# A change to a kernel

A Trainium2 kernel in raw Bass. Each change is traced through the code before it is run; then its result is given, and at the end why.

## The inputs

From the reference program:

~~~python
D_MODEL = 1024
BATCH = 1
SEQ = 1024
DEPTH = 2
DEC_BATCH = 8
DEC_SEQ = 1
PAST_LEN = 4096
PAGE_SIZE = 128
HEAD_DIM = 64
A_WIDTH = D_MODEL // 2
CONV_W = 3
B_HEADS = (D_MODEL // 2) // HEAD_DIM
B_KV_HEADS = 2
SWA_WINDOW = 128
C_WIDTH = D_MODEL // 2
POOL_WINDOWS = (2, 4, 8, 16)
POOL_GROUPS = len(POOL_WINDOWS)
POOL_GC = C_WIDTH // POOL_GROUPS
POOL_PAD = max(POOL_WINDOWS) - 1
D_HEADS = (D_MODEL // 2) // HEAD_DIM
DIL_PATTERNS = ((128, 1), (512, 4), (2048, 16))
DIL_MAX_WINDOW = max(w for w, _ in DIL_PATTERNS)
MEM_LEN = 256
CA_HEADS = 4
CA_HEAD_DIM = D_MODEL // CA_HEADS
FFN_HIDDEN = -(-8 * D_MODEL // (3 * 256)) * 256
N_EVEN = (DEPTH + 1) // 2
N_ODD = DEPTH // 2
EVEN_IN = 3 * A_WIDTH + (B_HEADS + 2 * B_KV_HEADS) * HEAD_DIM
EVEN_SPLITS = (A_WIDTH, 2 * A_WIDTH, 3 * A_WIDTH, 3 * A_WIDTH + B_HEADS * HEAD_DIM,
               3 * A_WIDTH + (B_HEADS + B_KV_HEADS) * HEAD_DIM)
EVEN_MIX = A_WIDTH + B_HEADS * HEAD_DIM
RMS_EPS = 1e-6
~~~

The reference program's inputs, by name, type and shape:

~~~text
x_prompt: float32 [1, 1024, 1024]
x_sample: float32 [8, 1, 1024]
mem_prompt: float32 [1, 256, 1024]
cache_conv: float32 [1, 8, 2, 512]
cache_swa_k: float32 [1, 8, 128, 2, 64]
cache_swa_v: float32 [1, 8, 128, 2, 64]
state_pool: float32 [1, 8, 15, 512]
cache_dil_k: float32 [1, 8, 2048, 8, 64]
cache_dil_v: float32 [1, 8, 2048, 8, 64]
cache_mem_k: float32 [2, 8, 256, 4, 256]
cache_mem_v: float32 [2, 8, 256, 4, 256]
norm_mix: float32 [2, 1024]
norm_ca: float32 [2, 1024]
norm_mem: float32 [2, 1024]
norm_ffn: float32 [2, 1024]
norm_final: float32 [1024]
w_in_even: float32 [1, 1024, 2304]
conv_w: float32 [1, 3, 512]
sinks: float32 [1, 8]
w_out_even: float32 [1, 1024, 1024]
w_in_odd: float32 [1, 1024, 2048]
pool_w: float32 [1, 4, 128, 128]
pool_scale: float32 [1, 512]
w_out_odd: float32 [1, 1024, 1024]
w_ca_q: float32 [2, 1024, 1024]
w_ca_kv: float32 [2, 1024, 2048]
w_ca_o: float32 [2, 1024, 1024]
w_ffn_in: float32 [2, 1024, 5632]
w_ffn_out: float32 [2, 2816, 1024]
~~~

## The kernel

This version passes the check below. Parts that the changes do not touch are left out, as marked.

~~~python
from contextlib import ExitStack
import numpy as np
import concourse.bass as bass
from concourse import mybir
F32 = mybir.dt.float32
F32R = mybir.dt.float32r
ALU = mybir.AluOpType
ACT = mybir.ActivationFunctionType
AX_X = mybir.AxisListType.X
P = 128
D = 1024
SEQ = 1024
BATCH_S = 8
TOK = SEQ + BATCH_S
# ... lines 15 to 17 left out
MEM = 256
FFN = 2816
FFN_STEPS = FFN // 256
HEAD = 64
PAIRS = 4
CA_HEADS = 4
# ... lines 24 to 28 left out
DILATIONS = ((128, 1), (512, 4), (2048, 16))
QB = SEQ // P
GAINS = ["mix0", "mix1", "ca0", "ca1", "mem0", "mem1", "ffn0", "ffn1", "final"]
STASH = 22
# ... lines 33 to 37 left out
def tile_plan(name):
# ... lines 39 to 51 left out
    if name == "att1":
        return three("dve") * 6
# ... lines 54 to 60 stand in the diff
def phases():
    out = []
# ... lines 63 to 99 left out
def at(event, phase, turn=0, k=0):
    base = CREDIT.get(event, 0)
    for name, turns, _, events in PHASES:
        per = events.get(event, 0)
        if name == phase:
            return turn * per + (base + k)
        base += turns * per
    raise KeyError(phase)
# ... lines 108 to 120 left out
    before = [j for j in range(p - 1, -1, -1) if plan[j][0] == bank]
# ... lines 122 to 136 left out
def pipeline(kind, emptying=False):
    n = len(JOBS[kind])
    for job in scoring(kind)[:SAMPLE_AT[kind] + 1]:
# ... lines 140 to 152 stand in the diff
        return max(0, qb - 1), min(2, qb + 1)
    if kind == "dil":
        return 0, qb + 1
    return 0, MEM // P
def heads_view(buf, kind, job, rows=P):
# ... lines 158 to 161 left out
def slot_value(layer, crossing, turn, part=0):
    base, per = (0, 1) if layer == 0 else (8, 1) if crossing else (4, 2)
    return turn * (16 * per) + 16 * (base + part + 1)
def stored_before(layer, crossing, turn, part=0):
# ... lines 166 to 176 left out
def program(nc, dram):
    ctx = ExitStack()
    with ctx:
        cursor = [16512]
        def place(name, shape, dt=F32, offset=None):
            size = -(-int(np.prod(shape[1:])) * 4 // 32) * 32
            if offset is None:
                offset = cursor[0]
                cursor[0] += size
            assert offset + size <= 229344, (name, offset + size)
            return nc.alloc_sbuf_tensor_at(name, shape, dt, offset=offset)
# ... lines 188 to 194 left out
        ident = place("ident", [P, P])
# ... lines 196 to 198 left out
        bias = place("bias", [P, 4])
        den = place("den", [P, 4])
# ... lines 201 to 208 stand in the diff
            at_, out = start or region, []
            for name, shape, dt in items:
                places[name] = at_
                out.append(place(name, shape, dt, offset=at_))
                at_ += -(-int(np.prod(shape[1:])) * 4 // 32) * 32
            return out
# ... lines 215 to 234 stand in the diff
            ("pool_b", [P, POOL_PAD + SEQ], F32), ("pool_d", [P, 2, TOK], F32),
            ("pool_hist", [P, 4, BATCH_S, POOL_PAD], F32), ("pool_w", [P, 4, P], F32), ("pool_rcp", [P, 4, 16], F32),
            ("pool_gain", [P, 4], F32), ("pool_s", [P, 2, BATCH_S], F32))
        g_hi, g_lo, mem_hi, mem_lo, ptc, qdc = over(
# ... lines 239 to 241 left out
        mem_raw = over(("mem_raw", [P, CH, MEM], F32), start=places["mem_lo"])[0]
        mem_sum = over(("mem_sum", [P, MEM], F32), start=places["ptc"])[0]
# ... lines 244 to 252 stand in the diff
            ("sq_all", [P, CH, TOK], F32))
        lin3 = ctx.enter_context(nc.psum_tensor("linear", [P, 3 * 512], F32))
        lin = [lin3[:, 512 * i:512 * i + 512] for i in range(3)]
        ps_s = ctx.enter_context(nc.psum_tensor("ps_scores", [P, 1024], F32))
        ps_t = ctx.enter_context(nc.psum_tensor("ps_turned", [P, 1024], F32))
        ps_o = ctx.enter_context(nc.psum_tensor("ps_mixed", [P, 512], F32))
# ... lines 259 to 262 left out
        sem = {n: ctx.enter_context(nc.semaphore(n)) for n in names}
# ... lines 264 to 280 left out
        def _(sp):
            sp.dma_start(gains[:], dram["gains"]).then_inc(loads["consts"], 16)
            sp.dma_start(ident[:], dram["ident"]).then_inc(loads["consts"], 16)
# ... lines 284 to 310 left out
        def _(pe):
            def past_waits():
                pe.sem_inc(gate_sem["pe"], 1)
# ... lines 314 to 322 left out
            def passes(out, slot, terms, unit_first=False, ready=None):
                n = len(terms)
                for k, (cols, hi, lo) in enumerate(terms):
                    if ready and ready(k) is not None:
                        pe.wait_ge(sem["lo_ready"], ready(k))
                    for j, (w, a) in enumerate(((w_hi, hi), (w_hi, lo), (w_lo, hi))):
                        mm = pe.matmul(out, w[:, slot, cols], a, start=(k == 0 and j == 0), stop=(k == n - 1 and j == 2))
                        if unit_first and k == 0 and j == 0:
                            mm.then_inc(sem["unit_started"], 1)
                mm.then_inc(sem["tile_done"], 1)
# ... lines 333 to 345 left out
            def turn_values(phase, turn, k, v, n, new):
                pe.wait_ge(sem[n[0]], n[1])
                pe.wait_ge(sem["mixed_out"], at("mixed_out", *new))
# ... lines 349 to 355 stand in the diff
                for what, job in pipeline(kind):
                    s, t = jobs_before + order_s(kind, job), jobs_before + order_t(job, n)
                    if what == "S":
                        pe.wait_ge(sem[freed], at(freed, phase, turn, jobs_before + max(order_s(kind, job) - 1, 0)))
# ... lines 360 to 362 left out
                        sc = score_banks[order_s(kind, job) % 2]
                        if job == "sample":
                            pe.wait_ge(sem["q_spread"], at("q_spread", phase, turn, part + 1))
                            if slots is not None:
# ... lines 367 to 381 stand in the diff
                                               start=(c == 0), stop=(c == 1))
                        else:
                            kb, nb = key_blocks(kind, job)
                            qb, heads = JOBS[kind][job]
                            for u, h in enumerate(heads):
                                r, at_ = HEAD * h, 512 * u
                                for o in range(0, nb * P, 512):
                                    w = min(512, nb * P - o)
                                    mm = pe.matmul(sc[:, at_ + o:at_ + o + w], q[r:r + HEAD, P * qb:P * qb + P],
                                                   k[r:r + HEAD, P * kb + o:P * kb + o + w], start=True, stop=True)
                        mm.then_inc(sem["scored"], 1)
                        if job == "sample" and turn_v:
                            turn_v()
                    elif what == "T":
# ... lines 396 to 417 stand in the diff
                        if job == "sample":
                            if slots is not None:
# ... lines 420 to 436 stand in the diff
                                    mm = pe.matmul(ps_o[:, P * c:P * c + P], vnat[:, m, P * c:P * c + P],
                                                   pt[:, P * m:P * m + P], start=(m == 0), stop=(m == 1))
                        else:
                            kb, nb = key_blocks(kind, job)
                            for u, h in enumerate(JOBS[kind][job][1]):
                                r = HEAD * h
                                for m in range(nb):
                                    o = STRIDE[kind] * u + P * m
                                    mm = pe.matmul(ps_o[r:r + HEAD, 0:P], vnat[:, kb + m, r:r + HEAD],
                                                   pt[:, o:o + P], start=(m == 0), stop=(m == nb - 1))
                        mm.then_inc(sem["mixed"], 1)
# ... lines 448 to 453 left out
            def cross(l):
# ... lines 455 to 457 left out
                pe.matmul(ps_o[:, 0:MEM], ones[:], mem_sum[:], start=True, stop=True).then_inc(sem["mem_summed"], 1)
                enter(ph)
                pe.wait_ge(sem["mem_lo"], at("mem_lo", f"norm_ca{l}", 0, 2))
                with pe.Fori(0, CA_HEADS) as i:
                    p = unit(ph, i, 0, 0, [(0, MEM)], mem_hi, mem_lo)
                    p = unit(ph, i, 1, p, TILES, g_hi, g_lo, chunk_ready(f"out{l}"))
                    for u in (2, 3):
                        p = unit(ph, i, u, p, [(0, MEM)], mem_hi, mem_lo)
                    p = unit(ph, i, 4, p, TILES, g_hi, g_lo)
# ... lines 467 to 472 stand in the diff
                                                  ident[:])
                        mm.then_inc(sem["v_turned"], 1)
# ... lines 475 to 481 stand in the diff
                ph = f"ffn{l}"
                sums_after(f"caout{l}")
# ... lines 484 to 511 left out
            pe.wait_ge(loads["att0"], ATT0_LOADS)
            with pe.Fori(0, PAIRS) as i:
                p = 0
# ... lines 515 to 521 stand in the diff
            linear_out("caout0", g_hi, g_lo, "casplit0")
            ffn(0)
            enter("pool1")
# ... lines 525 to 542 left out
            with pe.Fori(0, PAIRS // 2) as i:
                p = 0
                for part in range(2):
                    for u in range(3):
                        p = unit("att1", i, 3 * part + u, p, TILES, h_hi, h_lo)
# ... lines 548 to 554 stand in the diff
                              slots=slot_value(1, 0, i, part))
            linear_out("out1", h_hi, h_lo, "split1")
# ... lines 557 to 561 left out
        def _(act):
            def past_waits():
                act.sem_inc(gate_sem["act"], 1)
            def copy(out, in_, **kw):
                return act.activation(out, in_, ACT.Copy, **kw)
# ... lines 567 to 571 left out
            def follow(source, turn, k, n, a, b, sq=None):
# ... lines 573 to 577 left out
                past_waits()
                act.activation(sq_banks[k % 2][:, 0:b - a] if sq is None else sq, flat(xs), ACT.Square
                               ).then_inc(sem["squared"], 1)
                if hi is not None:
                    copy(flat(hi[:, n, a:b]), flat(xs), scale=gain).then_inc(sem["hi_ready"], 1)
# ... lines 583 to 587 left out
            def split(phase, mix, before, hi):
                act.wait_ge(sem["mixed_out"], at("mixed_out", phase))
                act.wait_ge(sem["freed_dve"], at("freed_dve", phase))
                act.wait_ge(sem["tile_done"], at("tile_done", phase))
                for t, (a, b) in enumerate(TILES):
                    for q in range(4):
                        c = slice(2 * q, 2 * q + 2)
                        copy(hi[:, c, a:b], mix[:, c, a:b]).then_inc(sem["hi_ready"], 1)
                act.wait_ge(sem["lo_ready"], at("lo_ready", phase, 0, 12))
            def values_in(vnat, vnew, phase, turn, k):
# ... lines 598 to 609 stand in the diff
                    if what == "S":
                        act.wait_ge(sem["biased"], at("biased", phase, turn, s + 1))
# ... lines 612 to 618 stand in the diff
                                dst = ps[:, :]
                            else:
# ... lines 621 to 623 left out
                            if kind == "swa":
                                sc = 2 if job == "sample" else h
                                act.activation(sink_exp[0:m, c:c + 1], sink8[0:m, sc:sc + 1], ACT.Exp, scale=scale,
                                               bias=bias[0:m, c:c + 1])
                            mm = act.activation(dst, src, ACT.Exp, scale=scale, bias=bias[0:m, c:c + 1],
                                                accum_out=den[0:m, c:c + 1])
                        mm.then_inc(sem["exped"], 1)
# ... lines 631 to 633 left out
                        if job == "sample" and turned_v:
                            turned_v()
# ... lines 636 to 658 stand in the diff
                            mm = copy(mix[r:r_end, bass.ds(chunk, 1), P * qb:P * qb + P],
                                      ps_o[r:r_end, 0:P].rearrange("p (a n) -> p a n", a=1))
                        mm.then_inc(sem["mixed_out"], 1)
            def cross(l):
                ph = f"cross{l}"
                with act.Fori(0, CA_HEADS) as i:
# ... lines 665 to 668 left out
                    act.dma_start(dram["mem_k"][l, bass.ds(i, 1)].rearrange("a p c n -> p (a c) n"), kc[:]).then_inc(stored["k"], 16)
                    act.wait_ge(sem["freed_dve"], at("freed_dve", ph, i, 10))
                    act.dma_start(dram["mem_v"][l, bass.ds(i, 1)].rearrange("a p c n -> p (a c) n"), vc[:]).then_inc(stored["v"], 16)
                    def values_turned():
# ... lines 673 to 679 stand in the diff
                follow_out(f"caout{l}")
                roots(f"norm_ffn{l}")
            def ffn(l):
                ph = f"ffn{l}"
                def step(i):
                    for c in range(2):
# ... lines 686 to 688 left out
                        for t, (a, b) in enumerate(TILES):
                            act.wait_ge(sem["hid_done"], at("hid_done", ph, i, 3 * c + t + 1))
                            copy(hid_hi[:, c, a:b], hid[:, a:b]).then_inc(sem["hid_hi"], 1)
# ... lines 692 to 705 left out
            for t, (a, b) in enumerate(TILES):
# ... lines 707 to 716 left out
                if t == 1:
                    for dst, name in ((ks0, "swa_k"), (vs0, "swa_v"), (stash, "stash"), (mask0, "mask0"), (smask0, "smask0")):
                        act.dma_start(dst[:], dram[name]).then_inc(loads["att0"], 16)
# ... lines 720 to 723 left out
            act.dma_start(dram["swa_k_out"], k0[:, SEQ - P:TOK]).then_inc(stored["k"], 16)
            act.dma_start(dram["swa_v_out"], v0[:, SEQ - P:TOK]).then_inc(stored["v"], 16)
            values_in(vnat0, vnew0, "kv0", 0, 0)
            with act.Fori(0, PAIRS) as i:
# ... lines 728 to 734 stand in the diff
                act.dma_start(mem_raw[:], dram["mem"]).then_inc(loads[f"mem{l}"], 16)
                split(f"split{l}", mix, f"att{l}", h_hi)
                act.wait_ge(loads[f"mem{l}"], 16)
# ... lines 738 to 742 left out
                for half in range(2):
                    for c in range(4 * half, 4 * half + 4):
                        mm = copy(mem_hi[:, c, :], mem_raw[:, c, :], scale=gains[:, g, c:c + 1])
                    mm.then_inc(sem["mem_hi"], 1)
# ... lines 747 to 753 left out
                act.activation(mem_rs[:], ps_o[:, 0:MEM], ACT.Sqrt, bias=eps[:, 0:1], scale=1.0 / D).then_inc(sem["mem_rooted"], 1)
# ... lines 755 to 766 left out
            for g in range(4):
                act.wait_ge(sem["freed_dve"], at("freed_dve", "pool1", 0, 3 * g + 3))
                act.dma_start(dram["pool_out"][g], pool_u[:, SEQ:POOL_PAD + TOK]).then_inc(stored["u"], 16)
# ... lines 770 to 774 left out
            act.dma_start(mask1[:], dram["mask1"]).then_inc(loads["att1"], 16)
            act.dma_start(smask1[:], dram["smask1"]).then_inc(loads["att1"], 16)
            with act.Fori(0, PAIRS // 2) as i:
                for part in range(2):
                    act.dma_start(kv_slot1[:, :], dram["dil_k"][bass.ds(2 * i + part, 1)].rearrange("a p n -> p (a n)")
                                  ).then_inc(loads["k_slot"], 16)
                    act.wait_ge(sem["freed_dve"], at("freed_dve", "att1", i, 9 * part + 9))
                    act.dma_start(dram["dil_k_out"][bass.ds(2 * i + part, 1)].rearrange("a p n -> p (a n)"), k1[:, :]
# ... lines 783 to 789 stand in the diff
            cross(1)
            ffn(1)
            for t, (a, b) in enumerate(TILES):
                for half in range(2):
                    act.wait_ge(sem["answered"], at("answered", "norm_final", 0, 2 * t + half + 1))
# ... lines 795 to 801 left out
        def _(dve):
            steps = [0]
            def past_waits():
                dve.sem_inc(gate_sem["dve"], 1)
# ... lines 806 to 809 left out
            def add_square(source, turn, k, a, b, sq=None, order=None, chain=3):
# ... lines 811 to 814 left out
                past_waits()
                dve.tensor_tensor(rs[:, a:b], sq_banks[k % 2][:, 0:b - a] if sq is None else sq, rs[:, a:b], ALU.add
                                  ).then_inc(sem["added"], 1)
            def low_part(source, turn, k, n, a, b):
                g, hi, lo = INTO[source]
                dve.wait_ge(sem["hi_ready"], at("hi_ready", source, turn, k + 1))
                past_waits()
# ... lines 822 to 828 left out
            def split(phase, mix, hi, lo):
# ... lines 830 to 849 left out
                            low_part(phase, i, p, n, a, b)
            def attention(phase, turn, kind, p, ps, mask, smask, part=0):
# ... lines 852 to 858 stand in the diff
                    if job == "sample":
                        return ps[:, :]
# ... lines 861 to 867 stand in the diff
                    if kind == "mem":
                        dve.tensor_reduce(peak[0:m, 2 * o:2 * o + 1], sc[0:m, 0:MEM], AX_X, ALU.max).then_inc(sem["peaked"], 1)
                    else:
                        dve.wait_ge(sem["turned"], at("turned", phase, turn, before + (0 if job == "sample" else max(0, job - RING[kind] + 1))))
                        past_waits()
# ... lines 873 to 884 left out
                    dve.wait_ge(sem["peaked"], at("peaked", phase, turn, s + 1))
                    c = slice(2 * o, 2 * o + len(heads))
# ... lines 887 to 893 stand in the diff
                    total = den
                    if kind == "swa":
# ... lines 896 to 913 left out
                    normalise(last)
                normalise(jobs[-1])
            def spread(q, qd, ph, turn, part, at_freed):
                dve.wait_ge(sem["freed_dve"], at_freed)
                past_waits()
                cols = qd[:, :, :].rearrange("p b n -> p (b n)")
                dve.tensor_copy(cols[0:HEAD, 0:P:18], q[0:HEAD, SEQ:TOK])
                dve.tensor_copy(cols[HEAD:P, 1:P:18], q[HEAD:P, SEQ:TOK]).then_inc(sem["q_spread"], 1)
            def cross(l):
                ph = f"cross{l}"
                dve.wait_ge(sem["tile_done"], at("tile_done", ph, 0, 1))
                dve.memset(qdc[:], 0.0).then_inc(dve_step, 1)
                dve.wait_ge(dve_step, CROSS_STEP[l])
                with dve.Fori(0, CA_HEADS) as i:
# ... lines 928 to 937 left out
                    past_waits()
                    for c in range(2):
                        op = dve.tensor_copy(qdc[:, c, :, :].rearrange("p b n -> p (b n)")[:, 0:64:9], qc[:, c, SEQ:TOK])
                    op.then_inc(sem["q_spread"], 1)
# ... lines 942 to 947 left out
            def ffn(l):
# ... lines 949 to 975 left out
                def squares(k, o, chain):
                    half, t, n = order[k]
                    a, b = TILES[t]
                    add_square(source, 0, k, a, b, sq=sq_all[:, 4 * half + n, a:b], order=o, chain=chain)
                def low(k):
                    half, t, n = order[k]
# ... lines 982 to 1017 left out
            with dve.Fori(0, PAIRS) as i:
                def step(k):
                    dve.wait_ge(dve_step, i * DVE_PER_TURN + (DVE_BASE + k))
                dve.tensor_copy(cur[:], stash[:, bass.ds(i, 1), :].rearrange("p a n -> p (a n)")).then_inc(dve_step, 1)
# ... lines 1022 to 1030 left out
                for t, (a, b) in enumerate(TILES):
                    dve.wait_ge(sem["freed_dve"], at("freed_dve", "att0", i, 3 + t + 1))
                    empty("att0", i, 6 + t, conv_u[:, 2 + a:2 + b], cgate[:, a:b])
                dve.wait_ge(sem["freed_dve"], at("freed_dve", "att0", i, 9))
                past = lambda r: cur[:, 3 + 8 * r:11 + 8 * r]
                dve.tensor_scalar(conv_t[:, 0:SEQ], conv_u[:, 0:SEQ], cur[:, 0:1], None, ALU.mult)
                dve.tensor_scalar(conv_t[:, SEQ:TOK], past(0), cur[:, 0:1], None, ALU.mult).then_inc(dve_step, 1)
# ... lines 1038 to 1045 left out
                dve.tensor_tensor(conv_t[:, :], conv_t[:, :], rs[:, :], ALU.mult).then_inc(dve_step, 1)
                step(6)
                for t, (a, b) in enumerate(TILES):
                    empty("att0", i, 9 + t, flat(mix0[:, bass.ds(i, 1), a:b]), conv_t[:, a:b])
                attention("att0", i, "swa", p0, ps0, mask0, smask0)
            def out_and_memory(l, mix):
                ph = f"norm_ca{l}"
                zero(ph)
                split(f"split{l}", mix, h_hi, h_lo)
                g = GAINS.index(f"mem{l}")
                for half, dst in enumerate((mem_sum[:], mem_half[:])):
                    dve.wait_ge(sem["mem_squared"], at("mem_squared", ph, 0, half + 1))
                    dve.tensor_reduce(dst, ps_s[:, :].rearrange("p (c n) -> p n c", c=4), AX_X, ALU.add
                                      ).then_inc(sem["mem_added"], 1)
                    dve.wait_ge(sem["mem_hi"], at("mem_hi", ph, 0, half + 1))
# ... lines 1061 to 1131 left out
def unit_list(i):
# ... lines 1133 to 1138 left out
    for l in range(2):
        if l == 0:
            w = i["w_in_even"][0]
            b0, c0, x0, q0, k0, v0 = 0, 512, 1024, 1536, 2048, 2176
# ... lines 1143 to 1160 left out
        for s in range(FFN_STEPS):
            for n in (2 * s, 2 * s + 1):
                units += [block(wi, n), block(wi[:, FFN:], n)]
            rows = wo[256 * s:256 * s + 256].reshape(2, P, 2, 512)
# ... lines 1165 to 1167 left out
def masks():
    def table(f, width):
        delta = (width - P) + np.arange(P)[:, None] - np.arange(width)[None, :]
        return f(delta).astype(np.float32)
    def window(delta):
        return np.where((delta >= 0) & (delta <= P), 0.0, NEG)
# ... lines 1174 to 1182 stand in the diff
    xs = np.concatenate([i["x_prompt"][0], i["x_sample"][:, 0]])
    out["x"] = fm(xs.T.reshape(CH, P, TOK).transpose(1, 0, 2))
    out["mem"] = fm(i["mem_prompt"][0].T.reshape(CH, P, MEM).transpose(1, 0, 2))
    g = np.stack([i["norm_mix"][0], i["norm_mix"][1], i["norm_ca"][0], i["norm_ca"][1], i["norm_mem"][0],
# ... lines 1187 to 1193 stand in the diff
    out["swa_v"] = fm(i["cache_swa_v"][0].transpose(1, 0, 2, 3).reshape(P, BATCH_S, 1, P))
    stash = np.zeros((P, PAIRS, STASH), np.float32)
    stash[:, :, 0:3] = i["conv_w"][0].reshape(CONV_W, PAIRS, P).transpose(2, 1, 0)
# ... lines 1197 to 1203 stand in the diff
    out["pool_w"] = fm(i["pool_w"][0].transpose(1, 0, 2))
    rcp = 1.0 / np.minimum(np.arange(16)[None, :] + 1, np.array(POOL_WINDOWS)[:, None])
    out["pool_rcp"] = fm(np.broadcast_to(rcp.astype(np.float32), (P, 4, 16)))
    out["pool_gain"] = fm(i["pool_scale"][0].reshape(4, P).T)
    rows = np.concatenate([2048 - w + d * np.arange(P) for w, d in DILATIONS])
# ... lines 1209 to 1220 left out
def kernel(**inputs):
# ... lines 1222 to 1233 left out
    swa = {n: o[f"swa_{n}_out"].T.reshape(P + BATCH_S, 2, HEAD) for n in "kv"}
    dil = {n: o[f"dil_{n}_out"].transpose(2, 0, 1).reshape(TOK, 8, HEAD) for n in "kv"}
    mem = {n: o[f"mem_{n}"].transpose(0, 4, 1, 3, 2).reshape(2, 1, MEM, CA_HEADS, 2 * P) for n in "kv"}
# ... lines 1237 to 1244 left out
~~~

## The check

Each version is built for the chip and then run in the instruction-level simulator with its race detector on. The run must end, and the outputs must be finite and agree with the reference within bounds. A version can fail by a data race, a semaphore race, a deadlock, NaN or inf, wrong values, a read of memory that it has not written, or a refusal by the build. The simulator fills memory that was never written with NaN and refuses most reads of bytes that still belong to an earlier tile.

## Change 1, to the kernel above

~~~diff
--- before.py
+++ after.py
@@ -54,7 +54,7 @@
     return []
 def job_events(n):
     return {e: n for e in ("scored", "peaked", "biased", "exped", "inverted", "normed", "turned", "turned_in",
-                           "mixed", "mixed_out")}
+                           "mixed", "mixed_out")} | {"drawn": 1, "redrawn": 1}
 PER_TILE = {"squared": 1, "added": 1, "hi_ready": 1, "lo_ready": 1}
 PER_NORM = {"zeroed": 1, "summed": 3, "rooted": 3, "rsqrted": 3}
 MEM_NORM = {"mem_squared": 2, "mem_added": 3, "mem_summed": 1, "mem_rooted": 1, "mem_rsqrted": 1, "mem_hi": 2, "mem_lo": 2}
@@ -140,13 +140,15 @@
         yield "S", job
     for s in range(SAMPLE_AT[kind], n + 3):
         step = [("S", s)] if s < n else []
+        if s == n + 1:
+            yield from (("V", n - 2), ("T", "sample"), ("V", "sample"), ("T", n - 1))
+            continue
         step = [(w, j) for w, j in (("V", s - 3), ("T", s - 2)) if 0 <= j < n] + step if emptying else \
             step + [(w, j) for w, j in (("V", s - 3), ("T", s - 2)) if 0 <= j < n]
         yield from step
-    yield "T", "sample"
-    yield "V", "sample"
+    yield "R", "sample"
 def order_t(job, n):
-    return n if job == "sample" else job
+    return n - 1 if job == "sample" else n if job == n - 1 else job
 def key_blocks(kind, job):
     qb = JOBS[kind][job][0]
     if kind == "swa":
@@ -201,8 +203,8 @@
         sink_exp = place("sink_exp", [P, 4])
         inv = place("inv", [P, 4])
         rs = place("rs", [P, TOK])
-        token_mask = place("token_mask", [16, BATCH_S])
-        sel = {kind: place(f"new_{kind}", [16, BATCH_S]) for kind in ("swa", "dil")}
+        token_mask = place("token_mask", [P, BATCH_S])
+        sel = {kind: place(f"new_{kind}", [P, BATCH_S]) for kind in ("swa", "dil")}
         region = cursor[0]
         places = {}
         def over(*items, start=None):
@@ -215,20 +217,20 @@
         def over_h(*items):
             assert sum(-(-int(np.prod(shape[1:])) * 4 // 32) * 32 for _, shape, _ in items) <= 2 * CH * TOK * 4
             return over(*items, start=h_place)
-        (mix0, q0, k0, v0, vnat0, vnew0, qd0, ps0, smask0, mask0, ks0, vs0, conv_u, cgate, conv_t, stash,
+        (mix0, q0, k0, v0, vnat0, vnew0, qd0, ps0, smask0, drawn0, mask0, ks0, vs0, conv_u, cgate, conv_t, stash,
          cur, sink8, rs2) = over(
             ("mix0", [P, CH, TOK], F32), ("q0", [P, TOK], F32), ("k0", [P, TOK], F32), ("v0", [P, TOK], F32),
             ("vnat0", [P, QB, P], F32), ("vnew0", [BATCH_S, P], F32), ("qd0", [P, BATCH_S, 16], F32),
-            ("ps0", [16, 129], F32), ("smask0", [16, 129], F32),
+            ("ps0", [P, 129], F32), ("smask0", [P, 129], F32), ("drawn0", [P, 256], F32),
             ("mask0", [P, 256], F32), ("ks0", [P, BATCH_S, 128], F32), ("vs0", [P, BATCH_S, 1, P], F32),
             ("conv_u", [P, 2 + TOK], F32), ("cgate", [P, TOK], F32), ("conv_t", [P, TOK], F32),
             ("stash", [P, PAIRS, STASH], F32), ("cur", [P, STASH], F32), ("sink8", [P, 3], F32),
             ("rs2", [P, TOK], F32))
         p0, pt0 = over(("p0", [P, 3, 512], F32), ("pt0", [P, 512], F32), start=places["cgate"])
-        (mix1, q1, k1, v1, vnat1, vnew1, qd1, p1, pt1, ps1, smask1, mask1, kv_slot1) = over(
+        (mix1, q1, k1, v1, vnat1, vnew1, qd1, p1, pt1, ps1, smask1, drawn1, mask1, kv_slot1) = over(
             ("mix1", [P, CH, TOK], F32), ("q1", [P, TOK], F32), ("k1", [P, TOK], F32), ("v1", [P, TOK], F32),
             ("vnat1", [P, QB, P], F32), ("vnew1", [BATCH_S, P], F32), ("qd1", [P, BATCH_S, 16], F32),
-            ("p1", [P, 2, 1024], F32), ("pt1", [P, 1024], F32), ("ps1", [16, 385], F32), ("smask1", [16, 385], F32),
+            ("p1", [P, 2, 1024], F32), ("pt1", [P, 1024], F32), ("ps1", [P, 385], F32), ("smask1", [P, 385], F32), ("drawn1", [P, 256], F32),
             ("mask1", [P, 1024], F32), ("kv_slot1", [P, BATCH_S * 384], F32))
         (_, pool_u, pool_a, pool_b, pool_d, pool_hist, pool_w, pool_rcp, pool_gain, pool_s) = over(
             ("mix1_", [P, CH, TOK], F32), ("pool_u", [P, POOL_PAD + TOK], F32), ("pool_a", [P, POOL_PAD + SEQ], F32),
@@ -244,9 +246,10 @@
         ones = over(("ones", [P, P], F32), start=places["qdc"])[0]
         mixc, kv_slotc, qc, kc, vnatc, p_c, psc, mem_rs = over_h(
             ("mixc", [P, CH, TOK], F32), ("kv_slotc", [P, BATCH_S * 512], F32), ("qc", [P, 2, TOK], F32),
-            ("kc", [P, 2, MEM], F32), ("vnatc", [P, 2, MEM], F32), ("p_c", [P, 2, 256], F32), ("psc", [8, 256], F32),
+            ("kc", [P, 2, MEM], F32), ("vnatc", [P, 2, MEM], F32), ("p_c", [P, 2, 256], F32), ("psc", [P, 256], F32),
             ("mem_rs", [P, MEM], F32))
         vc = over(("vc", [P, 2, MEM], F32), start=places["p_c"])[0]
+        drawnc = over(("drawnc", [P, 512], F32), start=places["qc"])[0]
         answer = over(("answer", [P, CH, TOK], F32))[0]
         hid_hi, hid_lo, gate, hid, sq_all = over(
             ("hid_hi", [P, 2, TOK], F32R), ("hid_lo", [P, 2, TOK], F32R), ("gate", [P, TOK], F32), ("hid", [P, TOK], F32),
@@ -349,7 +352,7 @@
                 for b in range(QB):
                     pe.transpose(ps_t[:, P * b:P * b + P], v[:, P * b:P * b + P], ident[:])
                 pe.transpose(ps_o[0:BATCH_S, 0:P], v[:, SEQ:TOK], ident[:]).then_inc(sem["v_turned"], 1)
-            def attention(phase, turn, kind, q, k, vnat, vnew, qd, p, pt, ps, ks, vs, emptied, part=0, slots=None, turn_v=None):
+            def attention(phase, turn, kind, q, k, vnat, vnew, qd, p, pt, ps, ks, vs, drawn, emptied, part=0, slots=None, turn_v=None):
                 n = len(JOBS[kind])
                 jobs_before = part * (n + 1)
                 freed = "exped" if kind == "mem" else "peaked"
@@ -367,15 +370,16 @@
                                 pe.wait_ge(loads["k_slot"], slots)
                             past_waits()
                             if kind == "mem":
-                                todo = [(sc[0:8, 0:256], qd[:, c, b, :], ks[:, b, c, :])
-                                        for b in range(BATCH_S) for c in range(2)]
+                                todo = [(sc[32 * (b % 4):32 * (b % 4) + 8, 0:256], qd[:, c, b, :], ks[:, b, c, :])
+                                        for c in range(2) for b in range(BATCH_S)]
                             else:
                                 nk = ks.shape[2]
-                                todo = [(sc[0:16, 0:nk], qd[:, b, :], ks[:, b, :]) for b in range(BATCH_S)]
-                                todo += [(sc[0:16, nk:nk + 1], qd[:, b, :], k[:, SEQ + b:SEQ + b + 1])
-                                         for b in range(BATCH_S)]
+                                todo = [(sc[32 * (b % 4):32 * (b % 4) + 16, 0:nk], qd[:, b, :], ks[:, b, :])
+                                        for b in range(BATCH_S)]
+                                todo += [(sc[32 * (b % 4):32 * (b % 4) + 16, nk:nk + 1], qd[:, b, :],
+                                          k[:, SEQ + b:SEQ + b + 1]) for b in range(BATCH_S)]
                             for j, (o, w, a) in enumerate(todo):
-                                mm = pe.matmul(o, w, a, start=(j == 0), stop=(j == len(todo) - 1), skip_group_check=True)
+                                mm = pe.matmul(o, w, a, start=(j < 4), stop=(j >= len(todo) - 4), skip_group_check=True)
                         elif kind == "mem":
                             for c in range(2):
                                 mm = pe.matmul(sc[:, 0:MEM], q[:, c, P * job:P * job + P], k[:, c, :],
@@ -396,22 +400,27 @@
                         if job == 0:
                             pe.wait_ge(sem["v_ready"], at("v_ready", "kv0" if kind == "swa" else phase,
                                                           0 if kind == "swa" else turn, 1 if kind == "swa" else part + 1))
+                            pe.wait_ge(sem["mixed_out"], at("mixed_out", phase, turn, jobs_before))
                         pe.wait_ge(sem["normed"], at("normed", phase, turn, s + 1))
                         past_waits()
                         if job == "sample":
-                            rows = 8 if kind == "mem" else 16
                             nkb = 2 if kind == "mem" else ks.shape[2] // P
                             for b in range(nkb):
-                                mm = pe.transpose(ps_t[:, rows * b:rows * b + rows], ps[:, P * b:P * b + P],
-                                                  ident[0:rows, 0:rows])
+                                mm = pe.transpose(ps_t[:, P * b:P * b + P], ps[:, P * b:P * b + P], ident[:])
                             if kind != "mem":
-                                mm = pe.transpose(ps_t[0:BATCH_S, 512:528], sel[kind][:], ident[0:rows, 0:rows])
+                                mm = pe.transpose(ps_t[0:BATCH_S, 512:640], sel[kind][:], ident[:])
                         else:
                             for u in range(len(JOBS[kind][job][1])):
                                 for b in range(key_blocks(kind, job)[1]):
                                     o = STRIDE[kind] * u + P * b
                                     mm = pe.transpose(ps_t[:, o:o + P], p[:, job % RING[kind], o:o + P], ident[:])
                         mm.then_inc(sem["turned"], 1)
+                    elif what == "R":
+                        pe.wait_ge(sem["drawn"], at("drawn", phase, turn, part + 1))
+                        past_waits()
+                        for b in range(4 if kind == "mem" else 2):
+                            mm = pe.transpose(ps_t[:, P * b:P * b + P], drawn[:, P * b:P * b + P], ident[:])
+                        mm.then_inc(sem["redrawn"], 1)
                     else:
                         pe.wait_ge(sem["turned_in"], at("turned_in", phase, turn, t + 1))
                         pe.wait_ge(sem["mixed_out"], at("mixed_out", phase, turn, t))
@@ -420,17 +429,19 @@
                                 pe.wait_ge(loads["v_slot"], slots)
                             past_waits()
                             if kind == "mem":
-                                todo = [(ps_o[:, 8 * c + b:8 * c + b + 1], vs[:, b, m, P * c:P * c + P],
-                                         pt[:, 8 * m + b:8 * m + b + 1])
-                                        for b in range(BATCH_S) for c in range(2) for m in range(2)]
+                                todo = [(ps_o[32 * (b % 4):32 * (b % 4) + 1, 256 * (b // 4):256 * (b // 4) + 256],
+                                         pt[:, P * m + 32 * (b % 4) + b:P * m + 32 * (b % 4) + b + 1], vs[:, b, m, :])
+                                        for m in range(2) for b in range(BATCH_S)]
                             else:
                                 nkb = ks.shape[2] // P
-                                todo = [(ps_o[:, 0:16], vnew[:, :], pt[0:BATCH_S, 16 * nkb:16 * nkb + 16])]
-                                todo += [(ps_o[:, 2 * b:2 * b + 2], vs[:, b, m, :],
-                                          pt[:, 16 * m + 2 * b:16 * m + 2 * b + 2])
-                                         for b in range(BATCH_S) for m in range(nkb)]
+                                row = lambda m, b: P * m + 32 * (b % 4) + 2 * b
+                                to = lambda b: ps_o[32 * (b % 4):32 * (b % 4) + 2, P * (b // 4):P * (b // 4) + P]
+                                todo = [(to(b), pt[:, row(m, b):row(m, b) + 2], vs[:, b, m, :])
+                                        for m in range(nkb) for b in range(BATCH_S)]
+                                todo += [(to(b), pt[0:BATCH_S, row(nkb, b):row(nkb, b) + 2], vnew[:, :])
+                                         for b in range(BATCH_S)]
                             for j, (o, w, a) in enumerate(todo):
-                                mm = pe.matmul(o, w, a, start=(j == 0), stop=(j == len(todo) - 1), skip_group_check=True)
+                                mm = pe.matmul(o, w, a, start=(j < 4), stop=(j >= len(todo) - 4), skip_group_check=True)
                         elif kind == "mem":
                             for c in range(2):
                                 for m in range(2):
@@ -467,6 +478,7 @@
                     p = unit(ph, i, 5, p, [(0, MEM)], mem_hi, mem_lo)
                     def turn_mem_values():
                         pe.wait_ge(sem["freed_dve"], at("freed_dve", ph, i, 10))
+                        pe.wait_ge(sem["mixed_out"], at("mixed_out", ph, i))
                         for c in range(2):
                             for m in range(2):
                                 mm = pe.transpose(ps_t[:, MEM * m + P * c:MEM * m + P * c + P], vc[:, c, P * m:P * m + P],
@@ -475,7 +487,7 @@
                     pe.wait_ge(sem["freed_dve"], at("freed_dve", ph, i, 9))
                     attention(ph, i, "mem", qc, kc, vnatc, None, qdc, p_c, ptc, psc,
                               kv_slotc[:, :].rearrange("p (b c n) -> p b c n", b=BATCH_S, c=2),
-                              kv_slotc[:, :].rearrange("p (b m d) -> p b m d", b=BATCH_S, m=2),
+                              kv_slotc[:, :].rearrange("p (b m d) -> p b m d", b=BATCH_S, m=2), drawnc,
                               [("freed_dve", at("freed_dve", ph, i, 10))], turn_v=turn_mem_values,
                               slots=slot_value(l, 1, i))
             def ffn(l):
@@ -515,7 +527,7 @@
                 for u in range(4):
                     p = unit("att0", i, u, p, TILES, h_hi, h_lo)
                 pe.wait_ge(sem["freed_dve"], at("freed_dve", "att0", i, 3))
-                attention("att0", i, "swa", q0, k0, vnat0, vnew0, qd0, p0, pt0, ps0, ks0, vs0,
+                attention("att0", i, "swa", q0, k0, vnat0, vnew0, qd0, p0, pt0, ps0, ks0, vs0, drawn0,
                           [("freed_dve", at("freed_dve", "att0", i, 12))])
             linear_out("out0", h_hi, h_lo, "split0")
             cross(0)
@@ -548,7 +560,7 @@
                     pe.wait_ge(sem["freed_dve"], at("freed_dve", "att1", i, 9 * part + 6))
                     attention("att1", i, "dil", q1, k1, vnat1, vnew1, qd1, p1, pt1, ps1,
                               kv_slot1[:, :].rearrange("p (b n) -> p b n", b=BATCH_S),
-                              kv_slot1[:, :].rearrange("p (b m d) -> p b m d", b=BATCH_S, m=3),
+                              kv_slot1[:, :].rearrange("p (b m d) -> p b m d", b=BATCH_S, m=3), drawn1,
                               [("freed_dve", at("freed_dve", "att1", i, 9 * part + 9))], part=part,
                               turn_v=lambda: turn_values("att1", i, k1, v1, ("freed_dve", at("freed_dve", "att1", i, 9 * part + 9)),
                                                          ("att1", i, part * (len(JOBS["dil"]) + 1))),
@@ -598,12 +610,12 @@
                 act.wait_ge(sem["v_turned"], at("v_turned", phase, turn, k + 1))
                 copy(vnat[:, :, :], ps_t[:, 0:1024].rearrange("p (b d) -> p b d", b=QB))
                 copy(vnew[:, :], ps_o[0:BATCH_S, 0:P]).then_inc(sem["v_ready"], 1)
-            def attention(phase, turn, kind, mix, chunk, p, pt, ps, part=0, values=None, turned_v=None):
+            def attention(phase, turn, kind, mix, chunk, p, pt, ps, drawn, part=0, values=None, turned_v=None):
                 n = len(JOBS[kind])
                 before = part * (n + 1)
                 scale = 1.0 / 16.0 if kind == "mem" else 1.0 / 8.0
                 nkb = {"swa": 1, "dil": 3, "mem": 2}[kind]
-                rows = 8 if kind == "mem" else 16
+                wide = 512 if kind == "mem" else 256
                 for what, job in pipeline(kind, emptying=True):
                     s, t = before + order_s(kind, job), before + order_t(job, n)
                     o = order_s(kind, job) % 2
@@ -612,7 +624,7 @@
                         if kind == "mem" and job != "sample" and job >= 2:
                             act.wait_ge(sem["turned"], at("turned", phase, turn, before + job - 1))
                         heads = (0,) if job == "sample" else JOBS[kind][job][1]
-                        m = rows if job == "sample" else P
+                        m = P
                         for u, h in enumerate(heads):
                             c = 2 * o + u
                             if job == "sample":
@@ -636,23 +648,36 @@
                     elif what == "T":
                         act.wait_ge(sem["turned"], at("turned", phase, turn, t + 1))
                         if job == "sample":
-                            mm = copy(pt[:, 0:rows * nkb], ps_t[:, 0:rows * nkb])
+                            mm = copy(pt[:, 0:P * nkb], ps_t[:, 0:P * nkb])
                             if kind != "mem":
-                                mm = copy(pt[0:BATCH_S, 16 * nkb:16 * nkb + 16], ps_t[0:BATCH_S, 512:528])
+                                mm = copy(pt[0:BATCH_S, P * nkb:P * nkb + P], ps_t[0:BATCH_S, 512:640])
                         else:
                             mm = copy(heads_view(pt, kind, job), heads_view(ps_t, kind, job))
                         mm.then_inc(sem["turned_in"], 1)
+                    elif what == "R":
+                        act.wait_ge(sem["redrawn"], at("redrawn", phase, turn, part + 1))
+                        past_waits()
+                        if kind == "mem":
+                            for half in range(2):
+                                a = SEQ + 4 * half
+                                mm = copy(mix[:, bass.ds(chunk, 2), a:a + 4],
+                                          ps_t[:, 256 * half:256 * half + 256:32].rearrange("p (c n) -> p c n", c=2))
+                        else:
+                            for h in range(2):
+                                r = HEAD * h
+                                mm = copy(mix[r:r + HEAD, bass.ds(chunk, 1), SEQ:TOK],
+                                          ps_t[r:r + HEAD, h:256:32].rearrange("p (a n) -> p a n", a=1))
+                        mm.then_inc(sem["mixed_out"], 1)
+                    elif job == "sample":
+                        act.wait_ge(sem["mixed"], at("mixed", phase, turn, t + 1))
+                        past_waits()
+                        copy(drawn[:, 0:wide], ps_o[:, 0:wide]).then_inc(sem["drawn"], 1)
                     else:
                         act.wait_ge(sem["mixed"], at("mixed", phase, turn, t + 1))
                         past_waits()
                         if kind == "mem":
-                            a, w = (SEQ, 8) if job == "sample" else (P * job, P)
-                            mm = copy(mix[:, bass.ds(chunk, 2), a:a + w],
-                                      ps_o[:, 0:2 * w].rearrange("p (c n) -> p c n", c=2))
-                        elif job == "sample":
-                            copy(mix[0:HEAD, bass.ds(chunk, 1), SEQ:TOK], ps_o[0:HEAD, 0:16:2].rearrange("p (a n) -> p a n", a=1))
-                            mm = copy(mix[HEAD:P, bass.ds(chunk, 1), SEQ:TOK],
-                                      ps_o[HEAD:P, 1:16:2].rearrange("p (a n) -> p a n", a=1))
+                            mm = copy(mix[:, bass.ds(chunk, 2), P * job:P * job + P],
+                                      ps_o[:, 0:2 * P].rearrange("p (c n) -> p c n", c=2))
                         else:
                             qb, heads = JOBS[kind][job]
                             r, r_end = HEAD * heads[0], HEAD * (heads[-1] + 1)
@@ -673,7 +698,7 @@
                         act.wait_ge(sem["v_turned"], at("v_turned", ph, i, 1))
                         copy(vnatc[:, :, :], ps_t[:, 0:512].rearrange("p (m d) -> p m d", m=2)).then_inc(sem["v_ready"], 1)
                         act.wait_ge(stored["v"], stored_before(l, 1, i + 1))
-                    attention(ph, i, "mem", mixc, 2 * i, p_c, ptc, psc,
+                    attention(ph, i, "mem", mixc, 2 * i, p_c, ptc, psc, drawnc,
                               values=(kv_slotc[:, :], dram["mem_cache_v"][l, bass.ds(i, 1)].rearrange("a p n -> p (a n)")),
                               turned_v=values_turned)
                 split(f"casplit{l}", mixc, ph, g_hi)
@@ -728,7 +753,7 @@
                 act.wait_ge(sem["freed_dve"], at("freed_dve", "att0", i, 9))
                 act.dma_start(dram["conv_out"][bass.ds(i, 1)].rearrange("a p n -> p (a n)"), conv_u[:, SEQ:2 + TOK]
                               ).then_inc(stored["u"], 16)
-                attention("att0", i, "swa", mix0, i + 4, p0, pt0, ps0)
+                attention("att0", i, "swa", mix0, i + 4, p0, pt0, ps0, drawn0)
             def out_and_memory(l, mix):
                 ph = f"norm_ca{l}"
                 act.wait_ge(sem["mixed_out"], at("mixed_out", f"split{l}"))
@@ -783,7 +808,7 @@
                                   ).then_inc(stored["k"], 16)
                     act.dma_start(dram["dil_v_out"][bass.ds(2 * i + part, 1)].rearrange("a p n -> p (a n)"), v1[:, :]
                                   ).then_inc(stored["v"], 16)
-                    attention("att1", i, "dil", mix1, 2 * i + (4 + part), p1, pt1, ps1, part=part,
+                    attention("att1", i, "dil", mix1, 2 * i + (4 + part), p1, pt1, ps1, drawn1, part=part,
                               values=(kv_slot1[:, :], dram["dil_v"][bass.ds(2 * i + part, 1)].rearrange("a p n -> p (a n)")),
                               turned_v=lambda: values_in(vnat1, vnew1, "att1", i, part))
             out_and_memory(1, mix1)
@@ -852,7 +877,6 @@
                 n = len(JOBS[kind])
                 before = part * (n + 1)
                 scale = 1.0 / 16.0 if kind == "mem" else 1.0 / 8.0
-                rows = 8 if kind == "mem" else 16
                 def width(job):
                     return ps.shape[1] if job == "sample" else P * key_blocks(kind, job)[1]
                 def place_of(job, u):
@@ -861,7 +885,7 @@
                     return p[:, job % RING[kind], STRIDE[kind] * u:STRIDE[kind] * u + width(job)]
                 def bias_of(job):
                     s, o = before + order_s(kind, job), order_s(kind, job) % 2
-                    m = rows if job == "sample" else P
+                    m = P
                     heads = (0,) if job == "sample" else JOBS[kind][job][1]
                     dve.wait_ge(sem["scored"], at("scored", phase, turn, s + 1))
                     sc = score_banks[o]
@@ -887,7 +911,7 @@
                     dve.tensor_scalar(bias[0:m, c], peak[0:m, c], -scale, None, ALU.mult).then_inc(sem["biased"], 1)
                 def normalise(job):
                     s, o = before + order_s(kind, job), order_s(kind, job) % 2
-                    m = rows if job == "sample" else P
+                    m = P
                     heads = (0,) if job == "sample" else JOBS[kind][job][1]
                     c = slice(2 * o, 2 * o + len(heads))
                     dve.wait_ge(sem["exped"], at("exped", phase, turn, s + 1))
@@ -1174,9 +1198,9 @@
     def dilated(delta):
         n = sum(((delta >= 0) & (delta <= w) & (delta % d == 0)).astype(int) for w, d in DILATIONS)
         return np.where(n > 0, 8.0 * np.log(np.maximum(n, 1)), NEG)
-    new = np.zeros((16, 385), np.float32)
+    new = np.zeros((P, 385), np.float32)
     new[:, 384] = 8.0 * np.log(3.0)
-    return table(window, 256), table(dilated, 1024), np.zeros((16, 129), np.float32), new
+    return table(window, 256), table(dilated, 1024), np.zeros((P, 129), np.float32), new
 def host_inputs(i):
     fm = lambda a: np.ascontiguousarray(a)
     out = {"w": unit_list(i)}
@@ -1187,7 +1211,10 @@
                   i["norm_mem"][1], i["norm_ffn"][0], i["norm_ffn"][1], i["norm_final"]])
     out["gains"] = fm(g.reshape(len(GAINS), CH, P).transpose(2, 0, 1))
     out["ident"] = np.eye(P, dtype=np.float32)
-    out["token_mask"] = fm(np.repeat(np.eye(BATCH_S, dtype=np.float32), 2, axis=0))
+    token = np.zeros((P, BATCH_S), np.float32)
+    for b in range(BATCH_S):
+        token[32 * (b % 4) + 2 * b:32 * (b % 4) + 2 * b + 2, b] = 1.0
+    out["token_mask"] = token
     out["cache_conv"] = fm(i["cache_conv"][0])
     out["state_pool"] = fm(i["state_pool"][0])
     out["swa_k"] = fm(i["cache_swa_k"][0].transpose(2, 3, 0, 1).reshape(P, BATCH_S, P))
@@ -1197,7 +1224,7 @@
     stash[:, :, 3:19] = i["cache_conv"][0].reshape(BATCH_S, 2, PAIRS, P).transpose(3, 2, 1, 0).reshape(P, PAIRS, 16)
     sinks = i["sinks"][0].reshape(2, PAIRS)
     stash[:, :, 19:21] = sinks.T[None]
-    stash[0:16, :, 21] = sinks[np.arange(16) % 2]
+    stash[:, :, 21] = sinks[np.arange(P) % 2]
     out["stash"] = stash
     out["mask0"], out["mask1"], out["smask0"], out["smask1"] = masks()
     out["pool_hist"] = fm(i["state_pool"][0].reshape(BATCH_S, POOL_PAD, 4, P).transpose(3, 2, 0, 1))
~~~

### Trace

1. Inventory, in diff order.
 - `job_events` gains `drawn` and `redrawn`, 1 each.
 - `pipeline` moves the sample's T and V ahead of the last job's T, and ends with `R sample`.
 - `order_t` gives the sample n-1 and job n-1 the value n.
 - `token_mask`, `sel`, `ps0`, `smask0`, `ps1`, `smask1`, `psc` grow to P partitions. `drawn0` and `drawn1` are new (1024 bytes each). `drawnc` (2048 bytes) lies over `qc`.
 - PE scoring puts token b in quadrant b%4, with `start` on j<4.
 - PE T adds a `mixed_out` wait at job 0. The sample transposes are full P, the new columns at `ps_t[0:8, 512:640]`.
 - PE R transposes `drawn` into `ps_t`, incrementing `redrawn`.
 - PE sample V swaps its operands and writes rows of `ps_o`.
 - `turn_mem_values` gains a `mixed_out` wait. Call sites pass `drawn*`.
 - ACT uses m = P. Its sample V copies `ps_o` to `drawn`, incrementing `drawn`. Its R copies `ps_t` to `mix`, incrementing `mixed_out`.
 - DVE uses m = P.
 - Host arrays for masks, token mask and stash column 21 follow.

2. Space. The att0 items total 78,880 bytes. The att1 items total 83,360 (mix 33,024, q/k/v 12,384, vnat 4,096, vnew and qd 1,024, p1 8,192, pt1 4,096, ps1 and smask1 3,136, drawn1 1,024, mask1 4,096, kv_slot1 12,288). The group with `g_hi`, `g_lo`, `mem_hi`, `mem_lo` already takes 82,432 before `ptc` and `qdc`, whose shapes are left out. The partition-only enlargements cost nothing, because `place` sizes from `shape[1:]`. The growth is 1 KiB in each of the att0 and att1 groups, and the start of the region is unseen, so the sum cannot be formed.

3. Scoring layout. Token b has its queries at columns 2b and 2b+1 of `qd[:, b, :]`, so they land in rows 32*(b%4)+2b and the next: b=0 at 0, b=3 at 102, b=7 at 110. The host `token_mask` uses the same rows. Does `start=(j < 4)` clear each region once? j=0..3 are b=0..3, one per quadrant. b=4 then adds in quadrant 0, and column nk, whose bit was cleared, is overwritten by b=0 and added to by b=4. The PSUM page of the Trainium skill gives the clear as one bank times the quadrants written, so quadrant groups are independent. For mem, c outermost also makes the first four b=0..3. This holds.

4. Rows 16..31 of each quadrant are not written by these matmuls, yet DVE now reduces with m = P. Those rows hold what an earlier tenant of the score bank left. `score_banks`, `SAMPLE_AT` and the norm's use of the banks are left out, so whether a first turn meets unwritten bytes cannot be settled here. The same question stands for `copy(drawn[:, 0:wide], ps_o[:, 0:wide])`: ordinary swa jobs write only `ps_o[..., 0:P]`, and columns 128..255 outside the two written rows per quadrant depend on unseen earlier writers.

5. Sample V operands. For swa, `pt[:, row:row+2]` is [128, 2] and `vs[:, b, m, :]` is [128, 128]; the output is 2 rows by 128 columns, at column 0 or 128. The extra term uses K=8 with `vnew`. For mem, one row by 256 columns ends at column 512, exactly one bank. The start partitions are 0, 32, 64, 96. `pt0` needs 256 columns of 512, `pt1` 512 of 1024. R reads `ps_t[r:r+HEAD, h:256:32]`: picks k=0..7 fall at 32k+h, whereas row 32*(b%4)+2b+h would be a score row. Is that a mismatch? The V output row is 32*(b%4)+h, because `to(b)` starts at 32*(b%4), and b//4 picks the 128-column block; column 128*(b//4)+32*(b%4)+h equals 32b+h. The mapping is right.

6. `drawnc` over `qc`. ACT writes it after `mixed` of the sample, which PE issues after every S of the turn. PE finishes matmuls in order, so all readings of `qc` by S are over. The next turn's `qc` tiles follow PE's R on the same queue, so their `tile_done` comes after R has read `drawnc`. No overlap in time.

7. Now the new order, with n jobs. The trip s=n gives V(n-3), T(n-2). The trip s=n+1 gives V(n-2), T(sample), V(sample), T(n-1). The trip s=n+2 gives V(n-1). Last comes R(sample). Both engines see this tail; `emptying` changes only the place of S.
 `normed`, waited on through s, follows scoring order and is unaffected. `turned` counts: T(sample) is number n, T(n-1) number n+1, which matches t+1 with t=n-1 and t=n. `turned_in` and `mixed` match in the same way.

8. `mixed_out` is the remaining count. PE's V does `pe.wait_ge(sem["mixed_out"], at("mixed_out", phase, turn, t))`. Take att0, turn 0, with values relative to the phase base.
 - V(0): t=0, needs 0.
 - V(1): needs 1, given by ACT's V(0).
 - V(n-2): needs n-2, given by V(0)..V(n-3).
 - V(sample): t=n-1, needs n-1, given by V(0)..V(n-2).
 - V(n-1): t=n, needs n.
 Who gives increment number n? ACT's sample V is `copy(drawn[:, 0:wide], ps_o[:, 0:wide]).then_inc(sem["drawn"], 1)`, with no `mixed_out`. After V(n-2) the count is n-1 and stays there through V(sample) and T(n-1).

9. Could ACT supply it otherwise? Its next item is V(n-1), which starts with `act.wait_ge(sem["mixed"], at("mixed", phase, turn, t + 1))`, value n+1. PE has issued `mixed` for jobs 0..n-2 and the sample, n in all; number n+1 comes from the very V(n-1) that PE holds behind `mixed_out` >= n. ACT's only other increment is in R, after V(n-1) in its stream, and R needs `redrawn`, which PE reaches only after V(n-1). The turn's total is still n+1 (n jobs plus R), so the phase constants fit, but the n-th arrives too late. `CREDIT` shifts the base alike for all these waits, and the earlier V waits use the exact number of finished jobs, so it leaves no spare count. PE and ACT wait on each other.

10. Other places. The added T(0) wait, `at(..., jobs_before)`, needs the previous part's n+1 increments, which R would complete; harmless by itself. `drawn` and `redrawn` are 1 per turn in `job_events`, while att1 waits at part+1. Whether that phase doubles its events is in left-out lines, and the names list is too.

11. Weighing. The circular wait occurs in att0 turn 0 on every schedule, for any n. Stale or unwritten PSUM rows (step 4) could be met slightly earlier, but rest on unseen lines. The forecast is a deadlock: PE at V(n-1) waiting for `mixed_out` >= n, ACT waiting for `mixed` >= n+1.

Verdict before the run: it deadlocks (chance of passing: 4 in 100).

### Result

The version deadlocked.

~~~text
DeadlockException: Deadlock detected!
simulate(): machine quiescent with 14 timeline(s) still parked — deadlock:
  Core 0: ACT waits for PE, PE waits for ACT.
  The program has branches, so an instruction said to be still to come may never run.
  Core 0: ACT is stuck at I-6733 (EventSemaphore, just before kernel.py:578): mixed (Sem121) is 8 and must be >= 9. PE I-818 (Matmult, kernel.py:456) adds 1 on each pass of its loop, and PE is stuck in that loop at I-942; 52 more instructions would add to it.
  Core 0: PE is stuck at I-942 (Matmult, kernel.py:456): mixed_out (Sem122) is 8 and must be >= 9. ACT I-6620 (Activation, kernel.py:578) adds 1 on each pass of its loop, and ACT is stuck in that loop at I-6733; 52 more instructions would add to it.
  Core 0: SP is stuck at I-11831 (FusedRegOps, just before kernel.py:294): unit_split (Sem137) is 9 and must be >= 10. PL I-203 (TensorTensor, kernel.py:311) adds 1 on each pass of its loop, and PL is stuck in that loop at I-208; 1 more instruction would add to it.
  Core 0: PL is stuck at I-208 (EventSemaphore, just before kernel.py:309): unit_started (Sem138) is 7 and must be >= 8. PE I-428 (Matmult, kernel.py:332) adds 1 on each pass of its loop, and PE is stuck in that loop at I-942; 57 more instructions would add to it.
  Core 0: DVE is st
~~~

## Trying a fix

Steps 8 and 9 found it: PE holds at `mixed_out` 8, wanting 9; ACT holds at `mixed` 8, wanting 9. The last V must wait for `drawn`, which frees `ps_o`. Step 10's slip likely holds too: two-part att1 needs two `drawn` and `redrawn` per turn.

~~~diff
--- before.py
+++ after.py
@@ -55,5 +55,5 @@
 def job_events(n):
     return {e: n for e in ("scored", "peaked", "biased", "exped", "inverted", "normed", "turned", "turned_in",
-                           "mixed", "mixed_out")} | {"drawn": 1, "redrawn": 1}
+                           "mixed", "mixed_out")} | {e: 1 + (n > 2 * QB + 1) for e in ("drawn", "redrawn")}
 PER_TILE = {"squared": 1, "added": 1, "hi_ready": 1, "lo_ready": 1}
 PER_NORM = {"zeroed": 1, "summed": 3, "rooted": 3, "rsqrted": 3}
@@ -424,5 +424,6 @@
                     else:
                         pe.wait_ge(sem["turned_in"], at("turned_in", phase, turn, t + 1))
-                        pe.wait_ge(sem["mixed_out"], at("mixed_out", phase, turn, t))
+                        emptied_by, count = ("drawn", part + 1) if job == n - 1 else ("mixed_out", t)
+                        pe.wait_ge(sem[emptied_by], at(emptied_by, phase, turn, count))
                         if job == "sample":
                             if slots is not None:
~~~

ACT's sample copy raises `drawn` before its last V, so PE can issue that V, and `mixed_out` still ends at n+1. The count of two rests on a guess at left-out lines. Stale or unwritten PSUM rows, copied whole into `drawn` and read in score banks, remain the main risk, most of all columns 256 to 511 of `ps_o` in the crossing. A pass is somewhat more likely than not. Chance of passing: 60 in 100.

The patched version read memory that it had not written, or went out of bounds.

~~~text
RuntimeError: Attempt to read data for psum tensor ps_mixed (id: 4) accessed memory that's partially uninitialized
~~~

### A second try, on top of the first

The first fault is gone: no deadlock shows, and an uninitialised read of `ps_mixed`, which is `ps_o`, now does. The deadlocked run had already passed the 256-column copy for swa, since ACT stood after it. The likely reader is therefore `copy(drawn[:, 0:wide], ps_o[:, 0:wide])` in the crossing, where change 1 sets `wide` to 512. Ordinary mem jobs fill columns 0 to 255; the sample writes one row per quadrant, so columns 256 to 511 of the other rows lack a printed writer. A repair can write those rows before the copy; two identity products do so and leave R's picks alone. The dil sample has the same slip: 385 score columns are read on 128 rows with 16 written per quadrant, so one product covers them.

~~~diff
--- before.py
+++ after.py
@@ -375,4 +375,5 @@
                             else:
                                 nk = ks.shape[2]
+                                pe.matmul(sc[:, 0:nk + 1], ident[:], k[:, 0:nk + 1], start=True, stop=True)
                                 todo = [(sc[32 * (b % 4):32 * (b % 4) + 16, 0:nk], qd[:, b, :], ks[:, b, :])
                                         for b in range(BATCH_S)]
@@ -431,4 +432,6 @@
                             past_waits()
                             if kind == "mem":
+                                for m in range(2):
+                                    pe.matmul(ps_o[:, 256 * m:256 * m + 256], ident[:], vs[:, 0, m, :], start=True, stop=True)
                                 todo = [(ps_o[32 * (b % 4):32 * (b % 4) + 1, 256 * (b // 4):256 * (b // 4) + 256],
                                          pt[:, P * m + 32 * (b % 4) + b:P * m + 32 * (b % 4) + b + 1], vs[:, b, m, :])
~~~

Every row of the 512 mixed columns and of the sample's score columns is now written with finite data. The later `start` clears the bits, so wanted rows overwrite the filler. The new products stand behind the same waits as the sample's own, on the same queue. Left over are the guessed count for att1's `drawn`, the unseen space total, and unwritten rows in a mem score bank. A pass is likelier than not. Chance of passing: 66 in 100.

The patched version passed the check.

The run confirms that the deadlock and the unwritten read are gone; the patched version was not run on a chip. It cures both and keeps the change, at the cost of filler products on PE. The score product and the count of two for `drawn`, a guess at left-out lines, were not tested alone. "Every row of" the score columns is too wide: the `mem` branch, `sc[32 * (b % 4):32 * (b % 4) + 8, 0:256]`, gets no filler, and the run passed without one. R picks no filler value: the two products on `ps_o` only see to it that the bytes which the copy reads have been written, and they compute nothing that the kernel keeps.

## Why change 1 failed

The rule comes from the code: a wait can be met only by an increment that does not itself depend on that wait. Before the change the sample's V came last and ACT incremented `mixed_out` at every V, so count and order agreed. A chip would hang too; the Trainium skill's page on debugging hangs lists unsatisfiable semaphore waits as a cause.

The second rule comes from the check: every byte that an ACT copy of PSUM reads must have been written, wanted or not. Before the change ACT read `ps_o[:, 0:2 * w]` with `w` 8 for the `mem` sample, and the sample's products wrote those 16 columns on all rows.

The trace in hindsight. Steps 8 and 9 decided the first fault. Step 9's remark on `CREDIT` reasoned around unseen lines; the printed values fit an offset of one and no spare count.

Step 4 asked the right question about `ps_o`, but looked at columns 128 to 255 in swa, a copy that the deadlocked run had passed. The second message fits the wider copy of the crossing, which the step did not take up; the run after the filler products bears that out. The step's question about the score banks is answered for swa and mem: the deadlocked run had already read the swa sample's scores on all 128 rows, and the run that passed gives the mem sample no filler. For dil, which the second try called the same slip, no run decides it, since the score product was added in the same patch.

The build ended, so the space of step 2 sufficed. Step 10's event count still rests on left-out lines: the patched version passed with a count of two, but no run tried a count of one past the deadlock.

To carry over. When a job is moved earlier in a pipeline and its completion increment is deferred to a later stage, recount every counted wait between the two and check that each can be met without the deferred increment. Where the wait also guards a buffer, check which semaphore now shows that the buffer has been read. Where a read is widened to whole tiles, check that every row and column of it has been written before, for each kind of job.
